# A change to a kernel

A Trainium2 kernel in raw Bass. Each change is traced through the code before it is run; then its result is given, and at the end why.

## The inputs

From the reference program:

~~~python
D_MODEL = 1024
BATCH = 1
SEQ = 2048
DEPTH = 2
N_META = 16
BLOCK = 128
ROPE_THETA = 10000.0
NORM_EPS = 1e-6
NEG_INF = -1e30
A_HEADS = 16
A_KV_HEADS = 2
A_HEAD_DIM = D_MODEL // A_HEADS
A_GROUP = A_HEADS // A_KV_HEADS
A_WINDOW = 128
A_Q_W = A_HEADS * A_HEAD_DIM
A_KV_W = A_KV_HEADS * A_HEAD_DIM
A_QKV = A_Q_W + 2 * A_KV_W
B_HEADS = 16
B_NOPE = 64
B_ROPE = 32
B_V = 64
B_Q_RANK = D_MODEL // 4
B_KV_RANK = D_MODEL // 8
B_IN = B_Q_RANK + B_KV_RANK + B_ROPE
N_GROUPS = 4
EXPERTS_PER_GROUP = 8
N_EXPERTS = N_GROUPS * EXPERTS_PER_GROUP
TOP_K = 2
D_EXPERT = D_MODEL // 4
MOE_BLOCK = 128
N_A_LAYERS = (DEPTH + 1) // 2
N_B_LAYERS = DEPTH // 2
kernel_name = "hybrid_swa_sink_mla_hier_moe_meta"
_drawn_inputs = setup_inputs
def setup_inputs(seed: int = 0) -> dict:
    key = jax.random.key(seed)
    ks = iter(jax.random.split(key, 32))
    f32 = jnp.float32
    def nrm(shape):
        return jax.random.normal(next(ks), shape, f32)
    def dense(shape, fan_in):
        return nrm(shape) * (fan_in ** -0.5)
    def gain(shape):
        return 1.0 + 0.02 * nrm(shape)
    return {
        "x": nrm((BATCH, SEQ, D_MODEL)),
        "meta_tokens": nrm((N_META, D_MODEL)),
        "attn_norm": gain((DEPTH, D_MODEL)),
        "ffn_norm": gain((DEPTH, D_MODEL)),
        "final_norm": gain((D_MODEL,)),
        "a_w_qkv": dense((N_A_LAYERS, D_MODEL, A_QKV), D_MODEL),
        "a_b_qkv": 0.02 * nrm((N_A_LAYERS, A_QKV)),
        "a_sinks": 0.5 * nrm((N_A_LAYERS, A_HEADS)),
        "a_w_o": dense((N_A_LAYERS, A_Q_W, D_MODEL), A_Q_W),
        "a_b_o": 0.02 * nrm((N_A_LAYERS, D_MODEL)),
        "b_w_in": dense((N_B_LAYERS, D_MODEL, B_IN), D_MODEL),
        "b_q_norm": gain((N_B_LAYERS, B_Q_RANK)),
        "b_kv_norm": gain((N_B_LAYERS, B_KV_RANK)),
        "b_w_uq": dense((N_B_LAYERS, B_Q_RANK, B_HEADS * (B_NOPE + B_ROPE)), B_Q_RANK),
        "b_w_ukv": dense((N_B_LAYERS, B_KV_RANK, B_HEADS * (B_NOPE + B_V)), B_KV_RANK),
        "b_w_o": dense((N_B_LAYERS, B_HEADS * B_V, D_MODEL), B_HEADS * B_V),
        "moe_w_group": dense((DEPTH, D_MODEL, N_GROUPS), D_MODEL),
        "moe_b_group": 0.01 * nrm((DEPTH, N_GROUPS)),
        "moe_w_router": dense((DEPTH, D_MODEL, N_EXPERTS), D_MODEL),
        "moe_b_router": 0.01 * nrm((DEPTH, N_EXPERTS)),
        "moe_w_gate": dense((DEPTH, N_EXPERTS, D_MODEL, D_EXPERT), D_MODEL),
        "moe_w_up": dense((DEPTH, N_EXPERTS, D_MODEL, D_EXPERT), D_MODEL),
        "moe_w_down": dense((DEPTH, N_EXPERTS, D_EXPERT, D_MODEL), D_EXPERT),
    }
def setup_inputs(seed=0):
    import zlib
    import numpy as np
    out = dict(_drawn_inputs(seed))
    spreads = {}
    factors = {'final_norm': 2.877,
     'a_sinks': 6.854,
     'b_q_norm': 5.696,
     'b_kv_norm': 6.176,
     'moe_b_group': 3.599}
    for name, (base, spread) in spreads.items():
        noise = np.random.default_rng([zlib.crc32(name.encode()), seed]).standard_normal(out[name].shape)
        drawn = base * np.exp(spread * noise) if base else spread * noise
        out[name] = __import__('jax').numpy.asarray(drawn.astype(out[name].dtype))
    for name, factor in factors.items():
        out[name] = (out[name] * factor).astype(out[name].dtype)
    return out
~~~

## The kernel

This version passes the check below. Parts that the changes do not touch are left out, as marked.

~~~python
import math
from contextlib import ExitStack
import concourse.bass as bass
import numpy as np
from concourse import mybir
F32 = mybir.dt.float32
F32R = mybir.dt.float32r
BF16 = mybir.dt.bfloat16
I32 = mybir.dt.int32
U32 = mybir.dt.uint32
ALU = mybir.AluOpType
ACT = mybir.ActivationFunctionType
AX = mybir.AxisListType
P = 128
D = 1024
DC = D // P
SEQ = 2048
META = 16
NT = 1 + SEQ // P
# ... lines 20 to 22 left out
HEADS, HD = 16, 64
QW, KVW = HEADS * HD, 2 * HD
# ... lines 25 to 43 left out
class At:
    def __init__(self, turn, c, unroll=2):
        self.turn, self.c, self.unroll = turn, c, unroll
# ... lines 47 to 59 left out
    def uses(self):
# ... lines 61 to 69 left out
def over_steps(eng, first, last, loop_from, loop_to, body, unroll=2):
# ... lines 71 to 98 left out
def tile_at(i):
    return slice(i.c, i.c + 1) if i.turn is None else bass.ds(i.n, 1)
def bcast(vec, n):
    return vec.rearrange("(a n) -> a n", a=1).to_broadcast([P, n])
def attention_a(nc, io, dram):
    with ExitStack() as ctx:
# ... lines 105 to 108 left out
        GW = [512, 512, QKV - 1024]
# ... lines 110 to 146 left out
        PRJ = s.ps("PRJ", [P, 512])
        S = s.ps("S", [P, 2, 2, 512])
# ... lines 149 to 188 left out
        with nc.Block() as block:
            @block.sync
            def _(sp):
                sp.dma_start(ident[:, :], io["ident"]).then_inc(early, 16)
                sp.dma_start(gcol[:, :], io["gain_a"]).then_inc(early, 16)
                def load_x(n):
# ... lines 195 to 197 left out
                    if n == 0:
                        sp.wait_ge(zeroed, 1)
                        sp.dma_start(x[0:META, 0, :], io["meta_tokens"]).then_inc(x_in[0], 16)
# ... lines 201 to 222 left out
                for k in range(4):
                    for g in range(2):
                        at = META * (2 * k + g)
                        sp.dma_start(vmeta[at:at + META, k, HD * g:HD * g + HD], v[0:META, 0, HD * g:HD * g + HD]).then_inc(vm_ready, 16)
# ... lines 227 to 233 left out
                for b in range(2):
                    sp.wait_ge(o_out[b], 16 * ((NT + 1 - b) // 2))
            @block.gpsimd
            def _(pool):
# ... lines 238 to 264 left out
                def scale(H):
# ... lines 266 to 272 left out
                    nc.gpsimd.tensor_tensor(pmeta[:, H % 2, :].rearrange("p (h k) -> p h k", k=META), heads[:, :, 0:META],
                                            by.unsqueeze(2).to_broadcast([P, 8, META]), ALU.mult).then_inc(scaled, 1)
# ... lines 275 to 299 left out
            def _(act):
# ... lines 301 to 318 left out
                def raise_k(n):
# ... lines 320 to 327 left out
                    nc.scalar.copy(k_hi[:, n % 4, META + P:BAND], PRJ[:, 0:P]).then_inc(qk_high, 1)
# ... lines 329 to 377 left out
            def _(dve):
# ... lines 379 to 382 left out
                def add(n, g):
# ... lines 384 to 387 left out
                    to, r = slice(512 * g, 512 * g + min(GW[g], QW + KVW - 512 * g)), rstd[:, n % 2:n % 2 + 1]
                    last = nc.vector.scalar_tensor_tensor(out=qk[:, n % 2, to], in0=PRJ[:, 0:to.stop - to.start], scalar=r,
                                                          in1=bqkv[:, to], op0=ALU.mult, op1=ALU.add)
# ... lines 391 to 398 left out
                def lower_k(n):
                    dve.wait_ge(qk_high, 3 * n + 3)
                    last = k_hi[:, n % 4, META + P:BAND].bitcast(F32)
                    if n == 0:
                        for r in range(4):
                            nc.vector.tensor_tensor(k_lo[:, r, 0:META], PRJ[:, 0:META], last[:, 0:META], ALU.subtract)
                    nc.vector.tensor_tensor(k_lo[:, (n + 1) % 4, META:META + P], PRJ[:, 0:P], last, ALU.subtract)
                    nc.vector.tensor_tensor(k_lo[:, n % 4, META + P:BAND], PRJ[:, 0:P], last, ALU.subtract).then_inc(qk_low, 1)
# ... lines 407 to 447 left out
                for q in range(NP + 8):
# ... lines 449 to 451 left out
                    if q < NP:
# ... lines 453 to 456 left out
                        for g in range(2):
                            j = 2 * i + g
                            last = nc.vector.tensor_tensor_reduce(out=z[:, q % 2, g, :], in0=S[:, q % 2, g, 0:BAND], in1=mask[:, min(n, 2), :],
# ... lines 460 to 482 left out
            def _(pe):
# ... lines 484 to 496 left out
                def project(n, g):
                    if g == 0:
                        pe.wait_ge(x_split, 2 * n + 2)
                    elif n >= 1:
# ... lines 501 to 503 left out
                    to, w = PRJ[:, 0:GW[g]], slice(512 * g, 512 * g + GW[g])
                    for c in range(DC):
                        if n == 0 and g == 0:
                            pe.wait_ge(w_split, c + 1)
                        nc.tensor.matmul(to, x_hi[:, c, :], w_hi[:, c, w], start=(c == 0), stop=False)
                        nc.tensor.matmul(to, x_hi[:, c, :], w_lo[:, c, w], start=False, stop=False)
                        last = nc.tensor.matmul(to, x_lo[:, c, :], w_hi[:, c, w], start=False, stop=(c == DC - 1))
# ... lines 511 to 536 left out
                for q in range(NP + 7):
                    n, k = divmod(q, PAIRS)
                    if q < NP:
# ... lines 540 to 545 left out
                        for c, (qs, ks) in enumerate(((q_hi, k_hi), (q_hi, k_lo), (q_lo, k_hi))):
                            for g in range(2):
                                last = nc.tensor.matmul(S[:, q % 2, g, 0:BAND], qs[HD * g:HD * g + HD, n % 2, k, :], ks[HD * g:HD * g + HD, n % 4, :],
# ... lines 549 to 552 left out
                    if 0 <= u < NP:
# ... lines 554 to 559 left out
                        for a in range(4):
                            g, b = divmod(a, 2)
                            last = nc.tensor.transpose(PT[:, i % 2, P * a:P * a + P], prob[:, H % 3, i, g, META + P * b:META + P * b + P], ident[:, :])
# ... lines 563 to 592 left out
def project_and_route(nc, io, dram, keep, layer):
    with ExitStack() as ctx:
# ... lines 595 to 597 left out
        skip = 0 if first else 1
        T = NT - skip
        loop_to = T - 1 - (T - 1 - 4) % 2
        def part(t):
            return t[P * skip:t.shape[0], :]
# ... lines 603 to 617 left out
        info = s.sb("info", [P, NT, 7])
# ... lines 619 to 687 left out
        with nc.Block() as block:
            @block.sync
            def _(sp):
                def weights(c):
                    if c >= 4:
                        sp.wait_ge(w_split, c - 3)
                    if first:
                        for g in range(2):
                            at = QW // 2 * g + HD * c
                            sp.dma_start(wo[HD * g:HD * g + HD, c % 4, :], io["a_w_o"][0, at:at + HD, :]).then_inc(w_in[c % 4], 16)
# ... lines 698 to 713 left out
                def load(i):
# ... lines 715 to 722 left out
                    elif i.turn is None and i.c == 0:
                        sp.dma_start(res[0:META, 0, :], io["meta_tokens"]).then_inc(res_in[0], 16)
# ... lines 725 to 729 left out
                def step(i):
                    if i.turn is None and i.c == 0:
# ... lines 732 to 742 left out
                    if i.turn is None and i.c == 0:
# ... lines 744 to 754 left out
            def _(pool):
# ... lines 756 to 764 left out
                def bias(i):
                    pool.wait_ge(res_in[i.slot], (i.uses + 1) * 16)
                    nc.gpsimd.tensor_tensor(res[:, i.slot, :], res[:, i.slot, :], bo[:, :], ALU.add).then_inc(biased, 1)
                def step(i):
                    if i.turn is None and i.c == 0 and first:
# ... lines 770 to 779 left out
                    if j.turn is None and j.c == -1:
# ... lines 781 to 784 left out
                    if j.live(T):
                        pool.wait_ge(placed, j.count(1, 1))
                        pool.sem_inc(held, 1)
                        for k in range(2):
                            pool.indirect_dma_start(dram["slot"], bass.IndirectOffsetOnAxis(ap=desti[:, j.slot, k:k + 1], axis=0),
# ... lines 790 to 794 left out
            def _(act):
                def split(i):
                    for b in range(2):
                        if b == 0:
                            act.wait_ge(o_in[i.slot], (i.uses + 1) * 16)
# ... lines 800 to 811 left out
                def step(i):
                    k = i.back(2)
                    if i.turn is None and i.c >= T and i.back(1).live(T):
# ... lines 815 to 834 left out
            def _(dve):
# ... lines 836 to 847 left out
                def route(j):
                    if j.turn is None and j.c == 0:
# ... lines 850 to 882 left out
                    about = info[:, skip:NT, :][:, tile_at(j), :].rearrange("p a k -> p (a k)")
# ... lines 884 to 894 left out
                    nc.vector.tensor_scalar(keep["weights"][:, skip:NT, :][:, tile_at(j), :].rearrange("p a k -> p (a k)"), eexp[:, :], esum[:, :], None, ALU.mult)
                    dve.drain().then_inc(weighed, 1)
                def place_tile(j):
                    dve.wait_ge(ranked, j.count(1, 1))
                    if j.after(2):
                        dve.wait_ge(scattered[j.slot], j.uses * 32)
                    about = info[:, skip:NT, :][:, tile_at(j), :].rearrange("p a k -> p (a k)")
# ... lines 902 to 912 left out
                def step(i):
                    j = i.back(1)
                    if j.live(T):
                        dve.wait_ge(rstd_ready, j.count(1, 1))
                        if j.after(2):
                            dve.wait_ge(xn_out[j.slot], j.uses * 16)
# ... lines 919 to 924 left out
                    if i.live(T):
                        for b in range(2):
                            dve.wait_ge(projected, i.count(2, 1 + b))
                            if b == 0:
                                if first:
                                    dve.wait_ge(biased, i.count(1, 1))
                                else:
                                    dve.wait_ge(res_in[i.slot], (i.uses + 1) * 16)
                                if i.after(2):
                                    dve.wait_ge(h_out[i.slot], i.uses * 16)
# ... lines 935 to 948 left out
            def _(pe):
# ... lines 950 to 956 left out
                def products(i, b, c):
                    w = slice(512 * b, 512 * b + 512)
# ... lines 959 to 969 left out
                def logit(j):
                    if j.turn is None and j.c == 0:
# ... lines 972 to 978 left out
                def step(i):
# ... lines 980 to 993 left out
                    if i.turn is None and i.c >= T and j.live(T):
# ... lines 995 to 1004 left out
def experts(nc, io, dram, keep, layer):
    with ExitStack() as ctx:
# ... lines 1007 to 1015 left out
        blocks = s.sb("blocks", [1, EXPERTS])
# ... lines 1017 to 1024 left out
        slot = s.sb("slot", [P, 4, 2, 2], I32)
# ... lines 1026 to 1036 left out
        G = s.ps("G", [P, 2, 512])
        U = s.ps("U", [P, 2, 512])
        Y = s.ps("Y", [P, 2, 512])
# ... lines 1040 to 1061 left out
        def pick(t, e):
            return t[e.c] if e.turn is None else t[bass.ds(e.n, 1)].rearrange("a p n -> (a p) n")
        def pick3(t, e):
            return t[e.c] if e.turn is None else t[bass.ds(e.n, 1)].rearrange("a p c n -> (a p) c n")
        with nc.Block() as block:
            @block.sync
            def _(sp):
# ... lines 1069 to 1074 left out
                def step(e):
                    if e.c == 0 and e.turn is None:
# ... lines 1077 to 1090 left out
                    if layer == 1 and (e.c in (2, 3, 4, 5) if e.turn is None else e.c == 6):
                        t = (e.c + 4) if e.turn is None else e.turn
                        at = slice(t, t + 1) if e.turn is None else bass.ds(t, 1)
                        sp.dma_start(keep["h"][:, at, :].rearrange("p a d -> p (a d)"),
                                     dram["h"][P:ROWS, :].rearrange("(t p) d -> t p d", p=P)[at, :, :].rearrange("a p d -> (a p) d")
# ... lines 1096 to 1104 left out
            def _(pool):
                def gather(e):
# ... lines 1107 to 1110 left out
                    pool.indirect_dma_start(x[:, e.slot4, :], None, dram["xn"],
                                            bass.IndirectOffsetOnAxis(ap=grow[:, e.slot4, 0:1], axis=0)).then_inc(x_in[e.slot4], 16)
                    pool.indirect_dma_start(xr[:, e.slot4, :], None, xn_parts,
                                            bass.IndirectOffsetOnAxis(ap=grow[:, e.slot4, 1:2], axis=0)).then_inc(xr_in[e.slot4], 16)
                def step(e):
# ... lines 1116 to 1121 left out
                    if f.live(EXPERTS):
# ... lines 1123 to 1126 left out
                        pool.indirect_dma_start(dram["y"], bass.IndirectOffsetOnAxis(ap=prow[:, f.slot4, 0:1], axis=0),
                                                y[:, f.slot, :], None, bounds_check=2 * ROWS - 1, oob_is_err=False).then_inc(y_out[f.slot], 16)
                        pool.indirect_dma_start(y_parts, bass.IndirectOffsetOnAxis(ap=prow[:, f.slot4, 1:2], axis=0),
# ... lines 1130 to 1134 left out
            def _(act):
                def step(e):
# ... lines 1137 to 1153 left out
                    if g.live(EXPERTS):
                        if g.after(2):
                            act.wait_ge(y_out[g.slot], g.uses * 32)
# ... lines 1157 to 1162 left out
            def _(dve):
# ... lines 1164 to 1174 left out
                def find_places(e):
                    if e.after(4):
                        dve.wait_ge(y_out[e.slot], (e.uses - 1) * 32)
# ... lines 1178 to 1180 left out
                def along(t, of, width):
                    return t.unsqueeze(2).to_broadcast([1, of, width])
                def across(t, of, width):
                    return t.unsqueeze(1).to_broadcast([1, of, width])
                def list_beyond(k):
# ... lines 1186 to 1191 left out
                    if k == 2:
                        nc.vector.reduce_sum(blocks[:, :], grid[:, :, 0:OVER], AX.X)
                    if k == 3:
                        nc.vector.tensor_tensor(grid[:, :, :], along(index[:, :], EXPERTS, EXPERTS), across(index[:, :], EXPERTS, EXPERTS), ALU.is_ge)
                    if k == 4:
                        nc.vector.tensor_tensor(grid[:, :, :], grid[:, :, :], across(blocks[:, :], EXPERTS, EXPERTS), ALU.mult)
# ... lines 1198 to 1204 left out
                    if k == 8:
                        nc.vector.tensor_tensor(grid[:, :, :], grid[:, :, :], across(blocks[:, :], BEYOND, EXPERTS), ALU.mult)
# ... lines 1207 to 1217 left out
                def step(e):
                    if e.c == 0 and e.turn is None:
# ... lines 1220 to 1234 left out
                    if e.turn is None and 1 <= e.c <= 10:
# ... lines 1236 to 1246 left out
                    if g.live(EXPERTS):
                        if g.after(2):
                            dve.wait_ge(y_out[g.slot], g.uses * 32)
# ... lines 1250 to 1253 left out
            def _(pe):
                pe.wait_ge(consts, 32)
                def step(e):
# ... lines 1257 to 1285 left out
                    if g.live(EXPERTS):
                        pe.wait_ge(d_split, g.count(1, 1))
                        pe.wait_ge(h_ready, g.count(1, 1))
                        for b in range(2):
                            if g.after(1):
                                pe.wait_ge(y_act if b else y_dve, g.count(2 if b else 1, 0))
                            for k in range(FC):
                                hi, lo = h_hi[:, g.slot, k, :], h_lo[:, g.slot, k, :]
                                w = slice(512 * b, 512 * b + 512)
                                to = Y[:, (b + g.c) % 2, :]
                                nc.tensor.matmul(to, hi, wd_hi[:, k, w], start=(k == 0), stop=False)
                                nc.tensor.matmul(to, hi, wd_lo[:, k, w], start=False, stop=False)
                                last = nc.tensor.matmul(to, lo, wd_hi[:, k, w], start=False, stop=(k == FC - 1))
# ... lines 1299 to 1306 left out
def combine_and_project_b(nc, io, dram, keep):
    with ExitStack() as ctx:
# ... lines 1309 to 1372 left out
        h_out, k_out, v_out, q_out = (s.sems(n, 2) for n in ("h_out", "k_out", "v_out", "q_out"))
        def columns(i):
            if i.turn is None:
                return slice(0, META) if i.c == 0 else slice(META + (i.c - 1) * P, META + i.c * P)
            return bass.ds(i.n * P - (P - META), P)
        with nc.Block() as block:
            @block.sync
            def _(sp):
                def load(i):
                    if i.after(2):
                        sp.wait_ge(xn_ready, i.back(2).count(1, 1))
                        sp.wait_ge(h_out[i.slot], i.uses * 16)
# ... lines 1385 to 1402 left out
                def step(i):
# ... lines 1404 to 1407 left out
                    if j.live():
                        sp.wait_ge(k_act, j.count(1, 1))
                        sp.wait_ge(k_dve, j.count(1, 1))
                        n = META if (j.turn is None and j.c == 0) else P
                        for a in range(2):
                            sp.dma_start(dram["kT"].rearrange("(c a) d t -> a d c t", a=2)[a][:, :, columns(j)],
                                         kT[HD * a:HD * a + HD, j.slot, :, 0:n]).then_inc(k_out[j.slot], 16)
                        sp.wait_ge(cT_ready, j.count(1, 1))
# ... lines 1416 to 1423 stand in the diff
                        sp.wait_ge(qT_dve, k.count(2, 2))
                        sp.sem_inc(passed, 1)
                        sp.dma_start(dram["qT"].rearrange("h d (t q) -> t d h q", q=P)[tile_at(k)].rearrange("a d h q -> (a d) h q"),
                                     qT[:, k.slot, :, :]).then_inc(q_out[k.slot], 16)
                    if i.back(-2).live() and i.after(0):
                        load(i.back(-2))
                over_steps(sp, 0, 3 + NT, 4, NT - 5, step, unroll=4)
                for b in range(2):
# ... lines 1432 to 1438 stand in the diff
                nc.gpsimd.memset(half[:, :], -0.5)
                pool.drain()
                def rope(x, rot, out, i, n):
# ... lines 1442 to 1480 left out
                over_steps(pool, -1, 2 + NT, 4, NT - 1, step, unroll=4)
            @block.scalar
            def _(act):
# ... lines 1484 to 1493 left out
                def step(i):
# ... lines 1495 to 1498 left out
                    if i.live():
# ... lines 1500 to 1502 left out
                        if i.turn is None and i.c == 0:
                            raise_win()
                    if j.live():
                        act.wait_ge(kp, j.count(2, 1))
                        if j.after(2):
                            act.wait_ge(k_out[j.slot], j.uses * 48)
# ... lines 1509 to 1515 stand in the diff
                        act.wait_ge(summed, h_next.count(1, 1))
                        nc.scalar.activation(hsq[:, :], h[:, h_next.slot, :], ACT.Square, accum_out=ssq[:, h_next.slot:h_next.slot + 1])
                        act.drain().then_inc(squared, 1)
                    if i.turn is None and i.c == 0:
# ... lines 1520 to 1531 left out
                    if k.live():
                        for a in (0, 2):
                            act.wait_ge(qflipped, k.count(4, a + 1))
                            if a == 0 and k.after(2):
                                act.wait_ge(q_out[k.slot], k.uses * 16)
# ... lines 1537 to 1541 left out
                over_steps(act, -1, 2 + NT, 4, NT - 1, step, unroll=4)
            @block.vector
            def _(dve):
                dve.wait_ge(gain_in, 16)
                def normalise(i):
                    dve.wait_ge(h_in[i.slot], (i.uses + 1) * 16)
                    dve.wait_ge(y_in[i.slot], (i.uses + 1) * 16)
                    for k in range(2):
                        w = keep["weights"][:, :, k][:, tile_at(i)]
# ... lines 1551 to 1573 left out
                def step(i):
                    j = i.back(1)
                    if j.live():
                        dve.wait_ge(cflipped, j.count(1, 1))
                        nc.vector.tensor_copy(ckT[:, :], B[:, 3, 2 * P:3 * P])
                        if j.after(2):
                            dve.wait_ge(k_out[j.slot], j.uses * 48)
# ... lines 1581 to 1585 left out
                    if i.live():
# ... lines 1587 to 1590 left out
                        if i.turn is None and i.c == 0:
                            lower_win()
                    if j.live():
                        dve.wait_ge(kp, j.count(2, 2))
# ... lines 1595 to 1601 stand in the diff
                    if i.turn is None and i.c == 0:
                        lower_ups()
                    k = i.back(2)
                    if k.live():
                        for a in (1, 3):
                            dve.wait_ge(qflipped, k.count(4, a + 1))
                            if a == 1 and k.after(2):
                                dve.wait_ge(q_out[k.slot], k.uses * 16)
                            nc.vector.tensor_copy(qT[:, k.slot, 4 * a:4 * a + 4, :].rearrange("p c t -> p (c t)"), B[0:QD, 4 + a, :]).then_inc(qT_dve, 1)
                    if i.live():
                        if i.turn is None and i.c == 0:
# ... lines 1613 to 1624 left out
                over_steps(dve, -1, 2 + NT, 4, NT - 1, step, unroll=4)
            @block.tensor
            def _(pe):
                pe.wait_ge(ident_in, 16)
                def three(to, hi, lo, w_hi, w_lo, first, end):
                    nc.tensor.matmul(to, hi, w_hi, start=first, stop=False)
                    nc.tensor.matmul(to, hi, w_lo, start=False, stop=False)
                    return nc.tensor.matmul(to, lo, w_hi, start=False, stop=end)
                def step(i):
# ... lines 1634 to 1642 left out
                    if j.live():
                        if j.turn is None and j.c == 0:
                            pe.wait_ge(ups_low, 3)
                        pe.wait_ge(cT_ready, j.count(1, 1))
                        for b in range(2):
                            if j.after(2):
                                pe.wait_ge(qT_dve if b else qT_act, j.back(2).count(2, 1))
                            for cc in range(4):
                                at = P * (4 * b + cc)
                                last = nc.tensor.matmul(B[:, 4 + b, P * cc:P * cc + P], wuk[:, at:at + P], ckT[:, :], start=True, stop=True)
                            last.then_inc(kp, 1)
                        pe.wait_ge(c_low, j.count(1, 1))
                        for b in range(2):
                            if j.after(2):
                                pe.wait_ge(qT_dve if b else qT_act, j.back(2).count(2, 2))
                            w = slice(512 * b, 512 * b + 512)
                            three(B[:, 6 + b, :], cT_hi[:, 2, :], cT_lo[:, 2, :], wuv_hi[:, w], wuv_lo[:, w], True, True).then_inc(vp, 1)
                    if i.live():
                        if i.turn is None and i.c == 0:
# ... lines 1662 to 1679 left out
                    if j.live():
                        for b in range(3):
# ... lines 1682 to 1685 left out
                            for cc in range(2):
                                w = slice(512 * b, 512 * b + 512)
# ... lines 1688 to 1697 left out
                over_steps(pe, 0, 2 + NT, 4, NT - 1, step, unroll=4)
def attention_b(nc, io, dram):
    PAIRS = HEADS // 2
    CK = 4
    NG = (NT - 1) // 4
# ... lines 1703 to 1705 left out
    def chunks_of(t):
        pieces = [(0, META)] + [(META + P * (b - 1), P) for b in range(1, t + 1)]
        return [(pieces[c][0], sum(n for _, n in pieces[c:c + CK])) for c in range(0, t + 1, CK)]
# ... lines 1709 to 1715 stand in the diff
    closes = {(p, g): U for U, (p, g, b) in enumerate(units)}
    scans = []
    for p in range(PAIRS):
# ... lines 1719 to 1723 left out
    for U in range(-1, NU):
        while taken < len(scans) and taken < (6 if U < 0 else min(U + 22, 2 * U + 9)):
# ... lines 1726 to 1728 left out
            if taken == len(scans) or scans[taken][:2] != scan[:2]:
                p, g = scan[:2]
                at = work[U] if U < 0 else work[U + 1]
                at.append(("reduce", p, g))
                at.append(("shift", p, g))
                assert U < 0 or U + 1 < opens[p, g]
    for (p, g), U in closes.items():
# ... lines 1736 to 1740 left out
    with ExitStack() as ctx:
        s = Space(nc, ctx, "ab")
        ident = s.sb("ident", [P, P])
        identb = s.sb("identb", [P, P], BF16)
        mask = s.sb("mask", [P, P], BF16)
        maskT = s.sb("maskT", [P, P], BF16)
# ... lines 1747 to 1749 left out
        v = s.sb("v", [P, 2, 2, NT, HD])
        pT = s.sb("pT", [P, RING, 2, 512])
        acc = s.sb("acc", [P, 2, 2, 512])
        mx = s.sb("mx", [P, 2, NT, NG + 1])
        m = s.sb("m", [P, 2, NT])
        den = s.sb("den", [P, 2, 512])
        o = s.sb("o", [P, 2, 512])
        S = s.ps("S", [P, 2, 512])
# ... lines 1758 to 1763 left out
        v_in = s.sems("v_in", 2)
# ... lines 1765 to 1768 left out
        scored = s.sem("scored")
        exped = s.sem("exped")
        summed = s.sem("summed")
# ... lines 1772 to 1785 stand in the diff
            g, kind, h = i // 4, i // 2 % 2, i % 2
            if kind == 0:
                cols = slice(P * (4 * g + 1), P * (4 * g + 5))
                return q_hi[0:QD, p % 2, h, cols], q_lo[0:QD, p % 2, h, cols]
            cols = slice(META + 512 * g if g else 0, META + 512 * (g + 1))
            r = QD if p < 2 else HD
            return k_hi[0:r, p % 2, h, cols], k_lo[0:r, p % 2, h, cols]
# ... lines 1793 to 1798 stand in the diff
                        sp.wait_ge(scored, 2 * PU * (p - 1))
                    for h in range(2):
                        sp.dma_start(k_lo[0:HD, b, h, :].bitcast(F32), dram["kT"][2 * p + h]).then_inc(raw_in[b], 16)
                        if p < 2:
                            sp.dma_start(k_lo[HD:QD, b, h, :].bitcast(F32), dram["kpeT"]).then_inc(raw_in[b], 16)
# ... lines 1804 to 1811 stand in the diff
                    for h in range(2):
                        sp.dma_start(q_lo[:, 0, h, qs].bitcast(F32), dram["qT"][h][:, qs]).then_inc(first_in[g], 16)
                        sp.dma_start(k_lo[0:HD, 0, h, ks].bitcast(F32), dram["kT"][h][:, ks]).then_inc(first_in[g], 16)
                        sp.dma_start(k_lo[HD:QD, 0, h, ks].bitcast(F32), dram["kpeT"][:, ks]).then_inc(first_in[g], 16)
                load_first(0)
                sp.dma_start(identb[:, :], io["identb"]).then_inc(consts, 16)
                sp.dma_start(mask[:, :], io["mask_b"]).then_inc(consts, 16)
# ... lines 1819 to 1826 stand in the diff
                for U in range(-1, NU + 8):
                    if U >= PU and U % PU == 0 and U // PU + 1 < PAIRS:
                        load(U // PU + 1)
                    for kind, p, *at in work[U]:
                        if kind == "divide":
                            g = at[0]
# ... lines 1833 to 1838 left out
            def _(pool):
# ... lines 1840 to 1851 left out
                def add(U):
                    p, g, b = units[U]
                    G, n, r = (NG * p + g) % 2, width(U), depth(U)
                    pool.wait_ge(exped, 2 * U + 2)
                    to = acc[0:r, G, :, 512 - n:512]
                    if U == opens[p, g]:
# ... lines 1858 to 1860 left out
                        nc.gpsimd.tensor_copy(to, pT[0:r, U % RING, :, 0:n]).then_inc(added, 1)
                    else:
                        nc.gpsimd.tensor_tensor(to, to, pT[0:r, U % RING, :, 0:n], ALU.add).then_inc(added, 1)
# ... lines 1864 to 1875 left out
            def _(act):
# ... lines 1877 to 1885 left out
                for U in range(NU):
                    p, u = divmod(U, PU)
                    n, r = width(U), depth(U)
# ... lines 1889 to 1891 left out
                    for h in range(2):
                        act.wait_ge(scored, 2 * U + h + 1)
                        nc.scalar.activation(pT[0:r, U % RING, h, 0:n], S[0:r, h, 0:n], ACT.Exp, scale=B_SCALE).then_inc(exped, 1)
# ... lines 1895 to 1902 left out
            def _(dve):
# ... lines 1904 to 1914 left out
                def shift(j, p, g):
                    dve.wait_ge(filled, j + 1)
                    cols = slice(P * (4 * g + 1), P * (4 * g + 5))
                    nc.vector.tensor_scalar(q_hi[QD:QD + 1, p % 2, :, cols], W[QD:QD + 1, j % 2, :, :], -1.0, None, ALU.mult).then_inc(shifted, 1)
                    dve.drain().then_inc(emptied, 1)
                def divide(j, p, g):
                    G = NG * p + g
# ... lines 1922 to 1928 left out
                for U in range(-1, NU + 8):
                    for job in work[U]:
                        kind, *at = job
                        if kind == "scan":
                            scan(index[job], *at)
                        if kind == "reduce":
                            reduce(*at)
                        if kind == "shift":
                            shift(index[job], *at)
                        if kind == "divide":
                            divide(index[job], *at)
            @block.tensor
            def _(pe):
                pe.wait_ge(consts, 16 * 4)
# ... lines 1943 to 1965 stand in the diff
                        pe.wait_ge(emptied, j - 1)
                def scan(j, p, g, t, c):
                    lo, n = chunks_of(t)[c]
                    pe.wait_ge(high, 16 * p + 4 * (g + 1))
                    room(j)
                    diagonal = c == len(chunks_of(t)) - 1
                    for h in range(2):
                        last = nc.tensor.matmul(W[:, j % 2, h, 0:n], q_hi[0:QD, p % 2, h, P * t:P * t + P], k_hi[0:QD, p % 2, h, lo:lo + n],
                                                start=True, stop=not diagonal)
                    if diagonal:
                        d = min(P, n)
                        for h in range(2):
                            last = nc.tensor.matmul(W[:, j % 2, h, n - d:n], identb[:, :], mask[:, 0:d], start=False, stop=True)
# ... lines 1979 to 1987 left out
                def divide(j, p, g):
                    G = NG * p + g
# ... lines 1990 to 1993 left out
                    last.then_inc(filled, 1)
                def attend(U):
                    p, g, b = units[U]
# ... lines 1997 to 2003 stand in the diff
                        last = nc.tensor.matmul(O[HD * h:HD * h + HD, G % 2, 512 - n:512], v[0:r, p % 2, h, b, :], pT[0:r, U % RING, h, 0:n],
                                                start=(U == opens[p, g]), stop=(U == closes[p, g]), skip_group_check=True)
                    last.then_inc(summed, 1)
                for U in range(-1, NU + 8):
                    if 0 <= U < NU:
                        score(U)
                    for job in work[U]:
                        kind, *at = job
                        if kind == "scan":
                            scan(index[job], *at)
                        if kind == "shift":
                            shift(index[job], *at)
                        if kind == "divide":
                            divide(index[job], *at)
# ... lines 2018 to 2021 left out
def experts_beyond(nc, io, dram, keep, layer):
    extra = keep["extra"]
    def entry(at, most):
        return nc.values_load(extra[0:1, at], min_val=0, max_val=most)
    n = entry(slice(0, 1), BEYOND)
    with nc.If(n > 0):
        with nc.Fori(0, BEYOND // 8) as o:
            with nc.If(n > o * 8):
                with nc.Fori(0, 8) as i:
                    at = o * 8 + i
                    with nc.If(n > at):
                        e = entry(bass.ds(at + 1, 1), EXPERTS - 1)
                        start = entry(bass.ds(at + (1 + BEYOND), 1), EXPERTS * STRIDE)
                        expert_block(nc, io, dram, layer, e, start)
def expert_block(nc, io, dram, layer, e, start):
    with ExitStack() as ctx:
# ... lines 2038 to 2042 left out
        slot = s.sb("slot", [P, 2], I32)
# ... lines 2044 to 2049 left out
        G = s.ps("G", [P, 512])
        U = s.ps("U", [P, 512])
        Y = s.ps("Y", [P, 2, 512])
# ... lines 2053 to 2055 left out
        def of_expert(t):
            return t[bass.ds(e, 1)].rearrange("a p n -> (a p) n")
        with nc.Block() as block:
            @block.sync
            def _(sp):
                sp.dma_start(slot[:, :], dram["slot"][bass.ds(start, P), :]).then_inc(slot_in, 16)
# ... lines 2062 to 2068 left out
            def _(pool):
                pool.wait_ge(slot_in, 16)
                pool.indirect_dma_start(x[:, :], None, dram["xn"], bass.IndirectOffsetOnAxis(ap=slot[:, 0:1], axis=0)).then_inc(x_in, 16)
                pool.wait_ge(y_ready, 2)
                pool.indirect_dma_start(dram["y"], bass.IndirectOffsetOnAxis(ap=slot[:, 1:2], axis=0), y[:, :], None,
# ... lines 2074 to 2114 left out
def finish(nc, io, dram, keep, out):
    with ExitStack() as ctx:
# ... lines 2117 to 2119 left out
        h = s.sb("h", [P, NT - 1 - EARLY, D])
        y = s.sb("y", [P, 8, 2, D])
        hsq = s.sb("hsq", [P, D])
        ssq = s.sb("ssq", [P, NT - 1])
        rstd = s.sb("rstd", [P, NT - 1])
# ... lines 2125 to 2134 left out
        NB = NT - 1
# ... lines 2136 to 2197 left out
def program(nc, io, out):
    dram = {}
    def scratch(name, shape, dt=F32):
        dram[name] = nc.dram_tensor(f"scratch_{name}", shape, dt, kind="Internal").ap()
# ... lines 2202 to 2209 left out
    scratch("v", (HEADS, P, NT, HD))
    with ExitStack() as ctx:
        s = Space(nc, ctx, "keep")
        keep = {"weights": s.sb("weights", [P, NT, 2]), "counts": s.sb("counts", [P, EXPERTS + 1]),
# ... lines 2214 to 2228 left out
def shape_constants():
    pos = np.zeros((NT, P), np.float32)
    pos[0, :META] = np.arange(META)
    pos[1:] = META + np.arange(SEQ).reshape(NT - 1, P)
# ... lines 2233 to 2240 left out
    mask[1:, :, 0:META] = 0
    mask[2, :, META:META + P] = np.where(k > q, 0, MASKED)
    mask[:, :, META + P:] = np.where(k <= q, 0, MASKED)
    pad = (np.arange(ROWS) >= META) & (np.arange(ROWS) < P)
# ... lines 2245 to 2250 left out
    return {
        "ident": np.eye(P, dtype=np.float32),
        "identb": np.eye(P).astype(bf),
# ... lines 2254 to 2262 left out
        "info": info.reshape(NT, P, 7).transpose(1, 0, 2).reshape(P, 7 * NT),
# ... lines 2264 to 2280 left out
~~~

## The check

Each version is built for the chip and then run in the instruction-level simulator with its race detector on. The run must end, and the outputs must be finite and agree with the reference within bounds. A version can fail by a data race, a semaphore race, a deadlock, NaN or inf, wrong values, a read of memory that it has not written, or a refusal by the build. The simulator fills memory that was never written with NaN and refuses most reads of bytes that still belong to an earlier tile.

## Change 1, to the kernel above

~~~diff
--- before.py
+++ after.py
@@ -1416,8 +1416,17 @@
                         sp.dma_start(dram["kpeT"][:, columns(j)], kpeT[:, j.slot, 0:n]).then_inc(k_out[j.slot], 16)
                         sp.wait_ge(v_act, j.count(1, 1))
                         sp.wait_ge(v_dve, j.count(1, 1))
-                        sp.dma_start(dram["v"].rearrange("h p t d -> t p h d")[tile_at(j)].rearrange("a p h d -> (a p) h d"),
-                                     v[:, j.slot, :].rearrange("p (h d) -> p h d", d=HD)).then_inc(v_out[j.slot], 16)
+                        values = v[:, j.slot, :].rearrange("p (h d) -> p h d", d=HD)
+                        blocks = dram["v"].rearrange("h p t d -> t p h d")
+                        if j.turn is None and j.c == 0:
+                            pieces = [(blocks[0][0:META // 2], 0, META // 2), (blocks[0][META // 2:META], META // 2, META)]
+                        elif j.turn is None:
+                            pieces = [(blocks[j.c - 1][META:P], 0, P - META), (blocks[j.c][0:META], P - META, P)]
+                        else:
+                            pieces = [(blocks[bass.ds(j.n - 1, 1)].rearrange("a p h d -> (a p) h d")[META:P], 0, P - META),
+                                      (blocks[bass.ds(j.n, 1)].rearrange("a p h d -> (a p) h d")[0:META], P - META, P)]
+                        for to, at, end in pieces:
+                            sp.dma_start(to, values[at:end]).then_inc(v_out[j.slot], 16)
                     k = i.back(3)
                     if k.live():
                         sp.wait_ge(qT_act, k.count(2, 2))
@@ -1432,7 +1441,7 @@
                     n = (NT + 1 - b) // 2
                     sp.wait_ge(h_out[b], 16 * n)
                     sp.wait_ge(k_out[b], 48 * n)
-                    sp.wait_ge(v_out[b], 16 * n)
+                    sp.wait_ge(v_out[b], 32 * n)
                     sp.wait_ge(q_out[b], 16 * n)
             @block.gpsimd
             def _(pool):
@@ -1509,7 +1518,7 @@
                         nc.scalar.copy(kT[:, j.slot, 0:4, :].rearrange("p c t -> p (c t)"), B[:, 4, :]).then_inc(k_act, 1)
                         act.wait_ge(vp, j.count(2, 1))
                         if j.after(2):
-                            act.wait_ge(v_out[j.slot], j.uses * 16)
+                            act.wait_ge(v_out[j.slot], j.uses * 32)
                         nc.scalar.copy(v[:, j.slot, 0:512], B[:, 6, :]).then_inc(v_act, 1)
                     h_next = i.back(-1)
                     if h_next.live():
@@ -1595,7 +1604,7 @@
                         nc.vector.tensor_copy(kT[:, j.slot, 4:8, :].rearrange("p c t -> p (c t)"), B[:, 5, :]).then_inc(k_dve, 1)
                         dve.wait_ge(vp, j.count(2, 2))
                         if j.after(2):
-                            dve.wait_ge(v_out[j.slot], j.uses * 16)
+                            dve.wait_ge(v_out[j.slot], j.uses * 32)
                         nc.vector.tensor_copy(v[:, j.slot, 512:D], B[:, 7, :]).then_inc(v_dve, 1)
                     if i.back(-1).live():
                         normalise(i.back(-1))
@@ -1709,7 +1718,7 @@
     units = []
     for p in range(PAIRS):
         for g in range(NG):
-            units += [(p, g, b) for b in [*range(1, 4 * g + 5), 0]]
+            units += [(p, g, b) for b in range(4 * g + 5)]
     NU = len(units)
     PU = NU // PAIRS
     opens = {(p, g): U for U, (p, g, b) in reversed(list(enumerate(units)))}
@@ -1772,14 +1781,12 @@
         added = s.sem("added")
         o_ready = s.sem("o_ready")
         o_out = s.sems("o_out", 2)
-        def first_tile(U):
-            p, g, b = units[U]
-            return max(4 * g + 1, b)
         def width(U):
             p, g, b = units[U]
-            return P * (4 * g + 5 - first_tile(U))
+            return 512 - max(0, P * (b - 4 * g) - META)
         def depth(U):
-            return P if units[U][2] > 0 else META
+            p, g, b = units[U]
+            return P if b < 4 * g + 4 else META
         def raw_count(p):
             return 16 * (6 * (p % 2) + 4 * (p // 2))
         def split_piece(p, i):
@@ -1793,6 +1800,11 @@
         with nc.Block() as block:
             @block.sync
             def _(sp):
+                def load_v(p):
+                    b = p % 2
+                    for h in range(2):
+                        sp.dma_start(v[:, b, h, 0:NT - 1, :], dram["v"][2 * p + h, :, 0:NT - 1, :]).then_inc(v_in[b], 16)
+                        sp.dma_start(v[0:META, b, h, NT - 1, :], dram["v"][2 * p + h, 0:META, NT - 1, :]).then_inc(v_in[b], 16)
                 def load(p):
                     b = p % 2
                     if p >= 2:
@@ -1804,8 +1816,7 @@
                         sp.dma_start(q_lo[:, b, h, P:ROWS].bitcast(F32), dram["qT"][2 * p + h][:, P:ROWS]).then_inc(raw_in[b], 16)
                     if p >= 2:
                         sp.wait_ge(summed, PU * (p - 1))
-                    for h in range(2):
-                        sp.dma_start(v[:, b, h, :, :], dram["v"][2 * p + h]).then_inc(v_in[b], 16)
+                    load_v(p)
                 oT = dram["oT"].rearrange("(n r) d -> r n d", r=P)
                 def load_first(g):
                     qs, ks = slice(P * (4 * g + 1), P * (4 * g + 5)), slice(META + 512 * g if g else 0, META + 512 * (g + 1))
@@ -1819,8 +1830,7 @@
                 sp.dma_start(ident[:, :], io["ident"]).then_inc(consts, 16)
                 sp.dma_start(maskT[:, :], io["mask_bT"]).then_inc(consts, 16)
                 load_first(1)
-                for h in range(2):
-                    sp.dma_start(v[:, 0, h, :, :], dram["v"][h]).then_inc(v_in[0], 16)
+                load_v(0)
                 for g in range(2, NG):
                     load_first(g)
                 load(1)
@@ -1943,23 +1953,26 @@
                 pe.wait_ge(cleared, 1)
                 def score(U):
                     p, g, b = units[U]
-                    n, at = width(U), P * first_tile(U)
-                    kb = slice(META + P * (b - 1), META + P * b) if b else slice(0, P)
+                    n, r = width(U), depth(U)
+                    at = P * (4 * g + 5) - n
+                    kb = slice(P * b, P * b + r)
                     if U == opens[1, 0]:
                         pe.wait_ge(cleared, 2)
                     if U == opens[p, g]:
                         pe.wait_ge(low, 16 * p + 4 * (g + 1))
                         pe.wait_ge(shifted, shift_count[p, g])
-                    diagonal = b >= 4 * g + 1
+                    diagonal = b >= 4 * g
+                    skip = META if b == 4 * g else 0
+                    m = min(n, P - skip)
                     for h in range(2):
-                        to, qs = S[:, h, 0:n], slice(at, at + n)
+                        to, qs = S[0:r, h, 0:n], slice(at, at + n)
                         if U >= 1:
                             pe.wait_ge(exped, 2 * U + h - 1)
                         nc.tensor.matmul(to, k_hi[:, p % 2, h, kb], q_hi[:, p % 2, h, qs], start=True, stop=False)
                         nc.tensor.matmul(to, k_hi[0:QD, p % 2, h, kb], q_lo[:, p % 2, h, qs], start=False, stop=False)
                         last = nc.tensor.matmul(to, k_lo[:, p % 2, h, kb], q_hi[0:QD, p % 2, h, qs], start=False, stop=not diagonal)
                         if diagonal:
-                            last = nc.tensor.matmul(S[:, h, 0:P], identb[:, :], maskT[:, :], start=False, stop=True)
+                            last = nc.tensor.matmul(S[0:r, h, 0:m], identb[:, 0:r], maskT[:, skip:skip + m], start=False, stop=True)
                         last.then_inc(scored, 1)
                 def room(j):
                     if j >= 2:
@@ -1997,7 +2010,7 @@
                     n, r, G = width(U), depth(U), NG * p + g
                     pe.wait_ge(exped, 2 * U + 2)
                     if U == opens[p, g]:
-                        pe.wait_ge(v_in[p % 2], 32 * (p // 2 + 1))
+                        pe.wait_ge(v_in[p % 2], 64 * (p // 2 + 1))
                         if G >= 2:
                             pe.wait_ge(o_ready, G - 1)
                     for h in range(2):
~~~

### Trace

1. Hunks in order.
   - Lines 1416–1432 (`sp`, phase B projection): the `v` tile store becomes two stores per tile, shifted by 16 rows. It touches DRAM `v` and `v_out`; the end wait becomes `32 * n`.
   - Lines 1518 and 1604: the `v_out` waits of `act` and `dve` become `uses * 32`.
   - Line 1718: `units` runs b over 0..4g+4, in order.
   - Lines 1781–1789: new `width` and `depth`; `first_tile` goes.
   - Lines 1800–1833: `load_v` makes four loads per pair on `v_in`.
   - Line 1953: `score` takes keys from `P*b`, with M = `r`, and a mask of width `m` starting at `skip`.
   - Line 2010: the `v_in` wait becomes `64 * (p // 2 + 1)`.

2. Store index. Key position is 0..15 for meta and 16+128(j-1)+i for row i of tile j.
   - Tile 1, `blocks[0][META:P]` from rows 0..111: positions 16..127, block 0. Rows 112..127 go to `blocks[1][0:META]`: positions 128..143. Agrees.
   - Tile 7 in the loop: `bass.ds(j.n - 1, 1)` gives block 6 partitions 16..127, and `bass.ds(j.n, 1)` gives block 7 rows 0..15.
   - Tile 16: block 15 rows 16..127, block 16 rows 0..15. NT = 17, so block 16 is in bounds.
   - Tile 0: two pieces of 8 rows cover block 0 rows 0..15; rows 16..127 of that SBUF tile are no longer stored.
   Each byte has one writer, so the pieces need no order among themselves. Source slices such as `values[112:128]` start at an odd place for an engine, but this is a DMA and dim 0 alone carries the partition. The shapes [112,16,64] and [16,16,64] match on both sides.

3. Does `v_out` still protect slot reuse? Slot 0 holds tiles 0, 2, ..., 16: nine tiles, 288 increments. Tile 2 has `uses` 1, so both writers wait for 32 before writing; tile 16 has `uses` 8 and waits for 256. The stores of tile 2 are issued only after `sp.wait_ge(v_act, ...)` and `v_dve`, which follow those waits. No increment of a later tile can therefore fill a wait for an earlier one, even though the two stores of one tile share a semaphore: the wait is for the full sum. The Trainium skill's DMA page says only the full count means landed, and the full count is what is asked. The end: slot 0, n = 9, 288; slot 1, n = 8, 256. Both equal what is issued.

4. Are new names disturbing anything in that step? `to`, `at`, `end`, `values`, `blocks` and `pieces` are local to `step`; the code after uses `k`, `qT` and `tile_at(k)`. `n` for `kT` was used before. Nothing is overwritten that a later line needs. The dynamic form `[bass.ds(..., 1)].rearrange("a p h d -> (a p) h d")` is followed by a static row slice, which only adds an offset. The index expression `j.n - 1` is arithmetic of the same sort as `i.n * P - (P - META)`.

5. `load_v`. The first load reads blocks 0..15, all 128 rows, shape [128,16,64]. By step 2 every row is written: block 0 by meta and tile 1, block 15 by tiles 15 and 16. The second reads rows 0..15 of block 16, written by tile 16. The unwritten rows 16..127 of block 16 are excluded on both sides.
   Count: two heads, two DMAs, 16 each: 64 per pair. Pair 0 waits `v_in[0]` at 64, pair 2 at 128, pair 1 `v_in[1]` at 64, pair 7 at 256. `load(2)` issues its `v` loads only after `summed` reaches PU, when pair 0 has met its 64. No early pass.

6. Unit geometry, g = 0: b = 0: width 512, depth 128; b = 1: 512-112 = 400; b = 2: 272; b = 3: 144; b = 4: 16, depth 16. For g = 3, b = 0..12 give 512, and b = 16 gives 16. PU is still the sum of 4g+5: 5+9+13+17 = 44, so `NU`, `opens`, `closes` and the schedule positions keep their values.
   Query start, g = 0, b = 1: `at` = 640-400 = 240, position 16+240-128 = 128 = P*b. For b = 4, `at` = 624, position 512. So the skipped columns are just those that see no key of the block. For b = 4g, `at` = 128(4g+1), position 512g+16.

7. Masks. `S[0:r]` gets `maskT[i, skip + j]`. The former line added `maskT[:, :]` with keys on rows and queries on columns, masked where key exceeds query.
   - b = 4g: row i is position 128b+i, column j is 128b+16+j. Masked means i > 16+j, which is column 16+j; m = min(512, 112) = 112, and beyond it nothing is masked.
   - b = 4g+1: skip 0, m = 128, i > j. Correct.
   - b = 4g+3: n = 144, m = 128, fits.
   - b = 4g+4: n = 16, r = 16, m = 16; `identb[:, 0:16]` gives 16 output rows over K = 128.
   Is a block below 4g entirely in the past? Its last position is at most 512g-1, below the first query 512g+16. Yes. No future key escapes the mask, so the row maximum from `scan` still bounds the exponent.

8. Readiness of keys and queries. Block 4g+4 ends at 512(g+1)+16 exclusive, which is the end of piece g: `META + 512 * (g + 1)`. From pair 1 on, the wait `low >= 16 * p + 4 * (g + 1)` covers that; block 16 ends at 2064, the last key. Queries start at 128(4g+1), inside what `shift` wrote for (p, g), and `shifted` is awaited at `opens`. Since b = 0 now opens each group, those waits are met before all of its units.

9. PSUM S. `to = S[0:r, h, 0:n]` lies in bank h; the first product has `start=True` over all n columns, and the mask adds on columns 0..m-1, all set. With r = 16 only quadrant 0 is cleared and written; the exp reads `S[0:16, h, 0:16]`. Per the Trainium skill's PSUM page, the bits are per quadrant and column, and the next unit starts anew, so leftovers in the other quadrants are harmless. `pe.wait_ge(exped, 2 * U + h - 1)` still asks for the previous reading of the same bank: U = 1, h = 0 needs 1.

10. O and `acc`. The opening unit is b = 0, width 512 and depth 128 for every g, so `start=True` covers `O[..., 0:512]` and `tensor_copy` fills all of `acc[0:128, G, :, 0:512]`. Middle units add to all 512 columns or to a right-hand part. The closing unit, b = 4g+4, adds 16 columns at 496..511, with `v[0:16, ..., b, :]` and `pT[0:16, ..., 0:16]`, both written.
    Does `stop=True` on only 16 columns leave the other columns open? The Trainium skill says `last_mm` has no effect on hardware, and the call carries `skip_group_check=True`. In `score`, a narrow `stop` after a wide start is already the pattern. What the builder does beyond that is not printed.

11. `exped`, `scored`, `summed` and `added` still rise by the same number per unit, so the ring of `pT`, the `o_ready` waits and the `divide` jobs see the same counts. The removed `first_tile` appears in no other printed line; the local `m` in `score` hides the SBUF tensor only there. Unprinted lines 1858–1860, 1889–1891 and 1922–1928 cannot be read.

12. Weighing: index, mask, counts and coverage close with real numbers. The riskiest new access is the load of packed block 15 and the 16 rows of block 16, closed by the pair of stores in `pieces` together with `sp.wait_ge(v_out[b], 32 * n)`. The remaining doubt is the builder's view of the narrow closing product and of the dynamic slices. The forecast is that the version passes.

Verdict before the run: it passes the check (chance of passing: 86 in 100).

### Result

The version passed the check. It also gave the right result on a Trainium2 chip.

## Why change 1 passed

A near version produced NaN or inf:

~~~text
NonfiniteError: scratch_v has 7168 nan elements, 5.147058823529411%
~~~

From that version to this one:

~~~diff
--- before.py
+++ after.py
@@ -1801,4 +1801,9 @@
             @block.sync
             def _(sp):
+                def load_v(p):
+                    b = p % 2
+                    for h in range(2):
+                        sp.dma_start(v[:, b, h, 0:NT - 1, :], dram["v"][2 * p + h, :, 0:NT - 1, :]).then_inc(v_in[b], 16)
+                        sp.dma_start(v[0:META, b, h, NT - 1, :], dram["v"][2 * p + h, 0:META, NT - 1, :]).then_inc(v_in[b], 16)
                 def load(p):
                     b = p % 2
@@ -1812,6 +1817,5 @@
                     if p >= 2:
                         sp.wait_ge(summed, PU * (p - 1))
-                    for h in range(2):
-                        sp.dma_start(v[:, b, h, :, :], dram["v"][2 * p + h]).then_inc(v_in[b], 16)
+                    load_v(p)
                 oT = dram["oT"].rearrange("(n r) d -> r n d", r=P)
                 def load_first(g):
@@ -1827,6 +1831,5 @@
                 sp.dma_start(maskT[:, :], io["mask_bT"]).then_inc(consts, 16)
                 load_first(1)
-                for h in range(2):
-                    sp.dma_start(v[:, 0, h, :, :], dram["v"][h]).then_inc(v_in[0], 16)
+                load_v(0)
                 for g in range(2, NG):
                     load_first(g)
@@ -2008,5 +2011,5 @@
                     pe.wait_ge(exped, 2 * U + 2)
                     if U == opens[p, g]:
-                        pe.wait_ge(v_in[p % 2], 32 * (p // 2 + 1))
+                        pe.wait_ge(v_in[p % 2], 64 * (p // 2 + 1))
                         if G >= 2:
                             pe.wait_ge(o_ready, G - 1)
~~~

The easiest place to break was block 16 of `dram["v"]`. The new stores pack values by key position. `(blocks[j.c][0:META], P - META, P)` for tile 16 is the only writer of block 16, and it fills rows 0..15. Rows 16..127 now have no writer.

The near version kept `sp.dma_start(v[:, b, h, :, :], dram["v"][2 * p + h])`, a load of all 17 blocks. Its message counts 7168 NaN elements: 112 rows × 64. The 5.147 % is that count over 128 × 17 × 64 = 139264, one head's load. That the first such load tripped it is likely; the message names only `scratch_v`.

The rule comes from the check: never-written memory is NaN. The passing version splits the load into `0:NT - 1` and `0:META, NT - 1`, exactly the written rows. Four loads of 16 per pair then need `64 * (p // 2 + 1)`, which it has.

`attend` uses `v[0:r, ...]` with `r` = 16 for block 16, so the stray rows would not have entered a product; the near version on a chip is not run. In the earlier kernel one store of `v[:, j.slot, :]` wrote all 128 rows of every block, which protected the whole-block load.

The trace in hindsight. Step 5 decided it: "The unwritten rows 16..127 of block 16 are excluded on both sides", the very rows whose count the near message gives. Recounted and right: `v_out` at 288 and 256, `v_in` at 64, 128 and 256, PU = 44, widths 512, 400, 272, 144, 16, and the mask widths 112, 128 and 16.

Step 7 rested on the contents of `mask_bT`, which are not printed, and step 11 left three unprinted ranges open. The run settles those for this program, along with step 10's doubt about the narrow closing product and step 12's about the dynamic slices; the chip result, given separately, was also right.

To carry over. When a change repacks a scratch tensor so that its last block is only partly written, compare the rows that the stores cover with the rows that each load reads, and recount the load's semaphore when it is split.
